# A change to a kernel

A Trainium2 kernel in raw Bass. Each change is traced through the code before it is run; then its result is given, and at the end why.

## The inputs

From the reference program:

~~~python
D_MODEL = 1024
BATCH = 1
SEQ = 1024
DEPTH = 1
DEC_BATCH = 8
DEC_SEQ = 8
PAST_LEN = 256
PAGE_SIZE = 128
H_DIFF = 4
HD_DIFF = 64
W_DIFF = H_DIFF * 2 * HD_DIFF
H_SB = 8
HD_SB = 64
W_SB = H_SB * HD_SB
N_BUCKETS = 32
MAX_DISTANCE = 128
Q_BLOCK = 128
PEER_HEADS = 8
PEER_KEYS = 128
PEER_TOPK = 16
PEER_KD = 128
N_EXPERTS = PEER_KEYS * PEER_KEYS
PEER_BLOCK = 256
EPS = 1e-6
IN_WIDTHS = (W_DIFF, W_DIFF, W_DIFF, W_SB, W_SB, W_SB, D_MODEL, D_MODEL)
W_IN = sum(IN_WIDTHS)
SPLIT_POINTS = tuple(sum(IN_WIDTHS[:i + 1]) for i in range(len(IN_WIDTHS) - 1))
kernel_name = "hybrid_diffattn_stickbreak_peer_step"
_drawn_inputs = setup_inputs
def setup_inputs(seed: int = 0) -> dict:
    key = jax.random.key(seed)
    ks = jax.random.split(key, 24)
    f32 = jnp.float32
    def nrm(k, shape, scale):
        return jax.random.normal(k, shape, f32) * scale
    n_pages = PAST_LEN // PAGE_SIZE
    n_used = DEC_BATCH * n_pages
    n_pool = n_used + (n_used + 3) // 4
    page_table = jax.random.permutation(ks[0], n_pool)[:n_used].reshape(DEC_BATCH, n_pages).astype(jnp.int32)
    return {
        "x_prompt": nrm(ks[1], (BATCH, SEQ, D_MODEL), 1.0),
        "x_sample": nrm(ks[2], (DEC_BATCH, DEC_SEQ, D_MODEL), 1.0),
        "cache_k_diff": nrm(ks[3], (DEPTH, n_pool, PAGE_SIZE, H_DIFF, 2 * HD_DIFF), 1.0),
        "cache_v_diff": nrm(ks[4], (DEPTH, n_pool, PAGE_SIZE, H_DIFF, 2 * HD_DIFF), 1.0),
        "cache_k_sb": nrm(ks[5], (DEPTH, n_pool, PAGE_SIZE, H_SB, HD_SB), 1.0),
        "cache_v_sb": nrm(ks[6], (DEPTH, n_pool, PAGE_SIZE, H_SB, HD_SB), 1.0),
        "page_table": page_table,
        "rel_bias": nrm(ks[7], (N_BUCKETS, H_DIFF), 0.5),
        "norm_mix": 1.0 + nrm(ks[8], (DEPTH, D_MODEL), 0.01),
        "w_in": nrm(ks[9], (DEPTH, D_MODEL, W_IN), D_MODEL ** -0.5),
        "lambda_q1": nrm(ks[10], (DEPTH, HD_DIFF), 0.1),
        "lambda_k1": nrm(ks[11], (DEPTH, HD_DIFF), 0.1),
        "lambda_q2": nrm(ks[12], (DEPTH, HD_DIFF), 0.1),
        "lambda_k2": nrm(ks[13], (DEPTH, HD_DIFF), 0.1),
        "subln_gain": 1.0 + nrm(ks[14], (DEPTH, 2 * HD_DIFF), 0.01),
        "w_proj_diff": nrm(ks[15], (DEPTH, W_DIFF, D_MODEL), W_DIFF ** -0.5),
        "w_proj_sb": nrm(ks[16], (DEPTH, W_SB, D_MODEL), W_SB ** -0.5),
        "w_out": nrm(ks[17], (DEPTH, D_MODEL, D_MODEL), D_MODEL ** -0.5),
        "norm_ffn": 1.0 + nrm(ks[18], (DEPTH, D_MODEL), 0.01),
        "peer_w_query": nrm(ks[19], (DEPTH, D_MODEL, PEER_HEADS * PEER_KD), D_MODEL ** -0.5),
        "peer_sub_keys": nrm(ks[20], (DEPTH, PEER_HEADS, 2, PEER_KEYS, PEER_KD // 2), (PEER_KD // 2) ** -0.5),
        "peer_u": nrm(ks[21], (DEPTH, N_EXPERTS, D_MODEL), D_MODEL ** -0.5),
        "peer_v": nrm(ks[22], (DEPTH, N_EXPERTS, D_MODEL), PEER_HEADS ** -0.5),
        "norm_final": 1.0 + nrm(ks[23], (D_MODEL,), 0.01),
    }
def setup_inputs(seed=0):
    import zlib
    import numpy as np
    out = dict(_drawn_inputs(seed))
    spreads = {}
    factors = {'norm_mix': 3.284,
     'lambda_q1': 6.052,
     'subln_gain': 21.727,
     'norm_ffn': 16.04,
     'norm_final': 33.849}
    for name, (base, spread) in spreads.items():
        noise = np.random.default_rng([zlib.crc32(name.encode()), seed]).standard_normal(out[name].shape)
        drawn = base * np.exp(spread * noise) if base else spread * noise
        out[name] = __import__('jax').numpy.asarray(drawn.astype(out[name].dtype))
    for name, factor in factors.items():
        out[name] = (out[name] * factor).astype(out[name].dtype)
    return out
~~~

## The kernel

This version passes the check below. Parts that the changes do not touch are left out, as marked.

~~~python
from contextlib import ExitStack
import numpy as np
import concourse.bass as bass
from concourse import mybir
F32 = mybir.dt.float32
U32 = mybir.dt.uint32
I32 = mybir.dt.int32
ALU = mybir.AluOpType
ACT = mybir.ActivationFunctionType
AX = mybir.AxisListType.X
ds = bass.ds
P = 128
D = 1024
KD = D // P
NPT = 8
NS = 64
# ... lines 17 to 19 left out
CH = 512
NCH = W_IN // CH
# ... lines 22 to 24 left out
TD = 8
# ... lines 26 to 30 left out
KS = PAST + TD
PH = 8
TK = 16
# ... lines 34 to 40 stand in the diff
ULAG = 6
VLAG = 24
GROUP = 16
JOIN_0 = 2
MERGE_AT = 62
# ... lines 46 to 51 stand in the diff
MAXD = 128
EPS = 1e-6
QA, KA, VA, QB, KB, VB, GA, GB = 0, 512, 1024, 1536, 2048, 2560, 3072, 4096
# ... lines 55 to 70 left out
def mask_rows():
    rows = np.zeros((BUCKETS + 2, HA + 1), np.float32)
    rows[BUCKETS, :] = NEG
    rows[BUCKETS + 1, HA] = NEG
    return rows
def build(nc, a, o):
# ... lines 77 to 80 left out
    def semaphore(name):
        return ctx.enter_context(nc.semaphore(name))
    proj_d = dram("proj_d", (T, W_IN))
    attn_d = dram("attn_d", (NS, D))
    dist_d = dram("dist_d", (HA + 1, LINE))
    slab_d = dram("slab_d", (HA + 1, P, SLAB))
    x_all = [a["x_prompt"].rearrange("b s d -> (b s) d"), a["x_sample"].rearrange("b s d -> (b s) d")]
# ... lines 88 to 90 left out
    with ctx:
        ps = ctx.enter_context(nc.psum_tensor("ps", [P, 8, CH], F32))
        def both(b):
            return ps[:, b:b + 2, :].rearrange("p b c -> p (b c)")
        def keep(name, shape, dt=F32):
            return ctx.enter_context(nc.sbuf_tensor(name, shape, dt))
        ident = keep("ident", [P, P])
        gain_mix = keep("gain_mix", [P, D])
# ... lines 99 to 105 stand in the diff
        val = keep("val", [P, NPT, D])
        gain_ffn = keep("gain_ffn", [P, D])
        gain_fin = keep("gain_fin", [P, D])
        xT_end = keep("xT_end", [P, KD, P + NS])
# ... lines 110 to 118 left out
        def tile_rows(t):
            return slice(t * P, t * P + P) if t < NPT else slice(SEQ, T)
# ... lines 121 to 128 left out
        def b_weights(j):
            return val[:, 3 + j, :].rearrange("p (k c) -> p k c", c=CH)
        def b_out(n):
            return val[:, NPT - 1, n * CH:(n + 1) * CH]
        def b_source(c, j):
            return w_in[:, 2 * j:2 * j + 2, c * CH:(c + 1) * CH]
        def projected(c, t):
            if c in KV_OF:
                rows = tile_rows(t) if t < NPT else slice(0, NS)
                return kv_out[t // NPT][KV_OF[c]][rows, :]
            return proj_d[tile_rows(t), c * CH:(c + 1) * CH]
        with ExitStack() as stage:
            def sb(name, shape, dt=F32):
                return stage.enter_context(nc.sbuf_tensor(name, shape, dt))
# ... lines 143 to 146 left out
            whi = sb("whi", [P, 2, KD, CH])
            wlo = sb("wlo", [P, 2, KD, CH])
            wraw = sb("wraw", [P, NWR, WB, CH])
            pout = sb("pout", [P, 3, CH])
            xin = sb("xin", [P, 2, D])
            xn = [sb("xn", [P, D])[:], val[:, NPT - 1, :]]
            sq = val[:, 2, :]
# ... lines 154 to 190 left out
            s_zero = semaphore("c_zero")
# ... lines 192 to 197 left out
            s_skc = semaphore("c_skc")
# ... lines 199 to 215 left out
            def unit_out(n):
# ... lines 217 to 219 left out
                if n in asked:
                    return gain_fin[:, (c // 3) * CH:(c // 3 + 1) * CH]
                return val[:, t, (c // 3) * CH:(c // 3 + 1) * CH]
            with nc.Block() as block:
                def load_x(sp, t):
                    if t >= 2:
                        sp.wait_ge(s_xn, t - 1)
                    src = x_all[0][t * P:(t + 1) * P, :] if t < NPT else x_all[1]
                    sp.dma_start(xin[0:height(t), t % 2, :], src).then_inc(s_x[t % 2], 16)
                def load_w(sp, n):
# ... lines 230 to 232 left out
                    sp.dma_start(wraw[:, n % NWR], w_in[:, q * WB:(q + 1) * WB, c * CH:(c + 1) * CH]).then_inc(s_w[n % NWR], 16)
                @block.sync
                def _(sp):
# ... lines 236 to 246 left out
                    sp.dma_start(gain_ffn[:], a["norm_ffn"][0:1, :].broadcast_to([P, D])).then_inc(s_gffn, 16)
# ... lines 248 to 254 left out
                def _(pool):
                    pool.memset(ident[:], 0.0).then_inc(s_zero, 1)
                    pool.wait_ge(s_zero, 1)
                    pool.affine_select(out=ident[:], in_=ident[:], compare_op=ALU.not_equal, fill=1.0,
                                       base=0, pattern=[[-1, P]], channel_multiplier=1).then_inc(s_ident, 1)
                    pool.memset(eps_t[:], EPS).then_inc(s_eps, 1)
                    pool.memset(flip[:], 0.0).then_inc(s_flip, 1)
# ... lines 262 to 268 stand in the diff
                    for j in range(NSL):
                        load_climb(pool, j)
                    for n in range(NU):
# ... lines 272 to 286 left out
                def _(dve):
                    def norm(t):
                        rows = height(t)
                        dve.wait_ge(s_rms, t + 1)
                        nc.vector.reciprocal(rstd[0:rows, t:t + 1], rms[0:rows, t:t + 1]).then_inc(s_rstd, 1)
# ... lines 292 to 296 left out
                        nc.vector.scalar_tensor_tensor(out=xn[t % 2][0:rows, :], in0=xin[0:rows, t % 2, :],
                                                       scalar=rstd[0:rows, t:t + 1], in1=gain_mix[0:rows, :],
                                                       op0=ALU.mult, op1=ALU.mult).then_inc(s_xn, 1)
                    def split_x(t):
                        for g in range(2):
                            dst = slice(4 * g, 4 * g + 4), slice(t * P, t * P + P)
                            dve.wait_ge(s_xhi, 2 * t + g + 1)
                            src = ps[:, g, :].rearrange("p (k r) -> p k r", r=P)
                            nc.vector.tensor_tensor(as_f32r(xlo[:, dst[0], dst[1]]), src, xhi[:, dst[0], dst[1]],
                                                    ALU.subtract).then_inc(s_xlo, 1)
                    def split_w(n):
                        c, q = n // 4, n % 4
                        blocks = slice(q * WB, (q + 1) * WB)
# ... lines 310 to 314 left out
                    def take_slab(j):
                        dve.wait_ge(s_flipped, j + 1)
                        nc.vector.tensor_copy(slab[:, j, :], ps[:, 6 + j % 2, :]).then_inc(s_slab, 1)
                    def take_dist():
                        for n in range(2):
                            cols = slice(n * CH, min((n + 1) * CH, LINE))
                            dve.wait_ge(s_dist, n + 1)
# ... lines 322 to 332 stand in the diff
                            nc.vector.tensor_tensor_reduce(out=prod[:, n, :], in0=lams[:, 2 * n, :], in1=lams[:, 2 * n + 1, :],
                                                           scale=1.0, scalar=0.0, op0=ALU.mult, op1=ALU.add,
                                                           accum_out=dots[:, n:n + 1]).then_inc(s_dot, 1)
# ... lines 336 to 366 left out
                def _(act):
                    def root(t):
                        rows = height(t)
                        act.wait_ge(s_x[t % 2], 16 * (t // 2 + 1))
                        nc.scalar.activation(sq[0:rows, :], xin[0:rows, t % 2, :], ACT.Square,
                                             accum_out=ssum[0:rows, t:t + 1]).then_inc(s_sum, 1)
                        act.wait_ge(s_sum, t + 1)
                        act.wait_ge(s_eps, 1)
                        nc.scalar.activation(rms[0:rows, t:t + 1], ssum[0:rows, t:t + 1], ACT.Sqrt,
                                             bias=eps_t[0:rows, :], scale=1.0 / D).then_inc(s_rms, 1)
                    def take_x(t):
                        rows = height(t)
                        for g in range(2):
                            act.wait_ge(s_xT, 2 * t + g + 1)
                            src = ps[:, g, :].rearrange("p (k r) -> p k r", r=P)[:, :, 0:rows]
                            if t < FIRST:
                                nc.scalar.copy(as_f32r(xhi[:, 4 * g:4 * g + 4, t * P:t * P + rows]), src).then_inc(s_xhi, 1)
# ... lines 384 to 391 left out
                    def take(n):
# ... lines 393 to 398 left out
                        nc.scalar.copy(unit_out(n), ps[:, n % 3 + 2, :]).then_inc(s_ev, 1)
                    def take_keys(n):
                        k, c, t = keyed.index(n), n // FIRST, n % FIRST
                        act.wait_ge(s_kT, k + 1)
                        nc.scalar.copy(keyT[:, 4 * (c // 3):4 * (c // 3) + 4, t * P:(t + 1) * P],
                                       ps[:, 5, :].rearrange("p (u r) -> p u r", r=P)).then_inc(s_kTc, 1)
                    act.dma_start(gain_mix[:], a["norm_mix"][0:1, :].broadcast_to([P, D])).then_inc(s_gain, 16)
# ... lines 406 to 438 left out
                def _(pe):
                    def turn_x(t):
                        rows = height(t)
                        pe.wait_ge(s_xn, t + 1)
                        for g in range(2):
# ... lines 444 to 447 left out
                            for k in range(4):
                                kt = 4 * g + k
                                m = nc.tensor.transpose(ps[:, g, k * P:k * P + rows],
                                                        xn[t % 2][0:rows, kt * P:(kt + 1) * P], ident[0:rows, 0:rows])
                            m.then_inc(s_xT, 1)
                    def product(n):
# ... lines 454 to 461 left out
                        for xp, wp in ((xlo, whi), (xhi, wlo), (xhi, whi)):
                            for kt in range(KD):
                                m = nc.tensor.matmul(ps[:, n % 3 + 2, :], as_f32r(xp[:, kt, t * P:(t + 1) * P]),
# ... lines 465 to 467 left out
                    def turn_keys(n):
# ... lines 469 to 472 left out
                        for q in range(4):
                            m = nc.tensor.transpose(ps[:, 5, q * P:(q + 1) * P], unit_out(n)[:, q * P:(q + 1) * P], ident[:])
                        m.then_inc(s_kT, 1)
                    def bias_lines():
                        pe.wait_ge(s_tab, 64)
                        for n in range(2):
                            cols = slice(n * CH, min((n + 1) * CH, LINE))
                            nc.tensor.matmul(ps[0:HA + 1, 6 + n, 0:cols.stop - cols.start], table[:], hot[:, cols],
                                             start=True, stop=True).then_inc(s_dist, 1)
                    def turn_sub_keys():
                        pe.wait_ge(s_dcopy, 2)
                        pe.wait_ge(s_subk, 32)
                        for h in range(PH):
                            nc.tensor.transpose(ps[:, 6 + h // 4, (h % 4) * P:(h % 4 + 1) * P],
                                                subk[:, h].rearrange("n c e -> n (c e)"), ident[:]).then_inc(s_skT, 1)
# ... lines 488 to 494 stand in the diff
                        nc.tensor.matmul(ps[:, 6 + j % 2, :], flip[:], slab[:, j, :], start=True, stop=True).then_inc(s_flipped, 1)
                    pe.wait_ge(s_ident, 1)
# ... lines 497 to 512 left out
        with ExitStack() as stage:
            def sb(name, shape, dt=F32):
                return stage.enter_context(nc.sbuf_tensor(name, shape, dt))
            ring = sb("t_ring", [P, R, D])
            big = sb("t_big", [P, 11, D])
            pTr = sb("t_pTr", [P, KD, P])
# ... lines 519 to 525 stand in the diff
            far = sb("t_far", [P, HA])
            bmask = sb("t_bmask", [P, P])[:]
            z = big[:, 3:5, :]
# ... lines 529 to 536 stand in the diff
            q_sb = big[:, 8, :]
            keys_sb = slots(3, 5)
            left = slots(9, 11)
# ... lines 540 to 552 left out
            top = sb("t_top", [P, 2 * PH, TK])
            topi = sb("t_topi", [P, 2 * PH, TK], U32)
            best = sb("t_best", [P, PH, TK])
            bestj = sb("t_bestj", [P, NSLOT], U32)
            topf, ja, jn = (big[:, 8, n * 2 * NSLOT:(n + 1) * 2 * NSLOT] for n in range(3))
            topf = topf.rearrange("p (h a) -> p h a", a=TK)
            ja, jn = (x.bitcast(U32).rearrange("p (c s) -> p c s", c=2) for x in (ja, jn))
            bits = big[:, 9, :].bitcast(U32).rearrange("p (b s) -> p b s", b=4)
            choice = pick.rearrange("p (s a) -> p s a", a=TK // 2)
            idx = sb("t_idx", [P, 2, NSLOT], U32)
            gexp = sb("t_gexp", [P, PH, TK])
            gsum = sb("t_gsum", [P, PH])
            grec = sb("t_grec", [P, PH])
# ... lines 566 to 589 left out
            s_T = semaphore("t_full")
            s_Tc = semaphore("t_taken")
# ... lines 592 to 595 left out
            s_xin = semaphore("m_xin")
# ... lines 597 to 605 left out
            s_h = semaphore("m_h")
# ... lines 607 to 620 left out
            s_ring = [semaphore(f"e_ring{n}") for n in range(R)]
# ... lines 622 to 866 left out
                    return t, ()
                return t, (sample_pieces if t == NPT else tile_pieces).get(b, ())
            NW = 24
# ... lines 870 to 876 stand in the diff
            kept_first = sum(first == 0 for home, first, last in kept)
            def is_kept(t, n):
                return n < len(kept) and kept[n][1] <= t <= kept[n][2]
            through_ring = [(t, n) for t in range(NPT + 1) for n in range(NW) if not is_kept(t, n)]
            def is_sample(t):
                return t == NPT
# ... lines 883 to 888 left out
            def turned(t, maps):
                return turned_keys(t) + 2 + maps * groups(t)
            def turned_all(t, of_merge):
                return turned(t, 12) + of_merge
            def tile(t):
                return slice(t * P, t * P + P)
            def out_rows(t):
                return NS if is_sample(t) else P
            HALVES = ((0, slice(0, NS)), (1, slice(NS, P)))
            def xn_of(t):
                return kpage[:, 0, :] if is_sample(t) else xn_sb[:]
            def scores_of(t, hf):
                kw = width(t)
                return ps[:, 2 + hf, 0:kw] if kw <= CH else both(2)[:, 0:kw]
            def z_of(u):
                return rest if u < HA and u % 2 else z
            def sync_attend(sp, t):
                kw = width(t)
                if t >= FIRST:
                    if t >= 3:
                        sp.wait_ge(s_rmsy, t - 2)
                    if t > FIRST:
                        sp.wait_ge(s_T, turned_keys(t - 1))
                    for n, c in enumerate((1, 4)):
                        sp.wait_ge(*stored(c, t))
                        sp.dma_start(key_rows[:, n * CH:(n + 1) * CH], projected(c, t)).then_inc(s_kin, 16)
# ... lines 915 to 920 left out
                    for n, c in enumerate((2, 5)):
                        sp.wait_ge(*stored(c, t))
                        sp.dma_start(val[:, t, n * CH:(n + 1) * CH], projected(c, t)).then_inc(s_v, 16)
                if t:
                    sp.wait_ge(s_T, turned_all(t - 1, 2))
                if t == 1:
                    sp.dma_start(gain_fin[:], a["norm_final"].rearrange("(o d) -> o d", o=1).broadcast_to([P, D])).then_inc(s_gfin, 16)
                for n, col in enumerate((QA, QB) if t else ()):
                    if t >= FIRST:
                        sp.wait_ge(*stored(3 * n, t))
                    sp.dma_start(o_sb[:, n * CH:(n + 1) * CH], proj_d[tile(t), col:col + CH]).then_inc(s_qin, 16)
                if t == 0:
                    for u in range(HA):
                        sp.dma_start(near[:, u, :], slab_d[u, :, SLAB - 2 * P:SLAB]).then_inc(s_bias, 16)
# ... lines 935 to 942 stand in the diff
                if t >= FIRST:
                    for c in (6, 7, 8, 9):
                        sp.wait_ge(*stored(c, t))
# ... lines 946 to 953 left out
            def sync_kept(sp, first):
                for n, (home, since, until) in enumerate(kept):
# ... lines 956 to 958 left out
                            src = src.rearrange("p (u r) -> p u r", r=P)
                        sp.dma_start(home, src).then_inc(s_wkept, 16)
# ... lines 961 to 966 stand in the diff
                    load = through_ring.index((t, n))
                    if load >= 4 and through_ring[load - 4][0] == t:
                        sp.wait_ge(s_wu, t * NW + through_ring[load - 4][1] + 1)
                    sp.dma_start(wring[:, load % 4, :], weights_of(n)).then_inc(s_wr[load % 4], 16)
            def sync_finish(sp, e):
                dst = y_out[1] if is_sample(e) else y_out[0][tile(e), :]
                sp.wait_ge(s_y_out, e + 1)
                sp.dma_start(dst, acc[0:out_rows(e), e % 2, :]).then_inc(s_yst, 16)
            def sync_sample(sp):
                sp.dma_start(pages[:], a["page_table"].rearrange("(o b) g -> o (b g)", o=1)).then_inc(d_pt, 16)
                sp.wait_ge(s_Oc, NPT * 2)
                for n, (c0, c1) in enumerate(((0, 3), (1, 4))):
                    sp.dma_start(qk[:, n, 0:CH], projected(c0, NPT)).then_inc(d_qk, 16)
                    sp.dma_start(qk[:, n, CH:D], projected(c1, NPT)).then_inc(d_qk, 16)
                sp.wait_ge(d_pt, 16)
                def load(b, which, done):
                    for g in range(PAGES):
                        page = sp.value_load(pages[0:1, b * PAGES + g:b * PAGES + g + 1], min_val=0, max_val=last_page)
                        for n in range(2):
                            dst = kpage[:, g, :] if which == 0 else vpage[:, b % 2, g, :]
                            sp.dma_start(dst[:, n * CH:(n + 1) * CH],
# ... lines 988 to 992 left out
                def load_values(b):
# ... lines 994 to 996 left out
                    for n, c in enumerate((2, 5)):
                        sp.dma_start(vnew[:, b % 2, n * CH:(n + 1) * CH],
# ... lines 999 to 1007 left out
                for b in range(NB_DEC):
# ... lines 1009 to 1011 left out
                    rows = slice(b * TD, (b + 1) * TD)
                    for h in range(HA):
                        sp.dma_start(attn_d[rows, h * P:(h + 1) * P],
                                     oa[h * TD:(h + 1) * TD, h * P:(h + 1) * P]).then_inc(d_store, 16)
                    for h in range(HB):
                        sp.dma_start(attn_d[rows, CH + h * 64:CH + (h + 1) * 64],
# ... lines 1018 to 1020 left out
                    if b == 3:
                        sync_finish(sp, NPT - 2)
                        for _half, to in HALVES:
                            sp.dma_start(x_sb[to, :], x_all[1]).then_inc(s_xin, 16)
                            sp.dma_start(gates[to, :], proj_d[SEQ:T, GA:W_IN]).then_inc(s_gin, 16)
                sp.wait_ge(d_store, 16 * NB_DEC * (HA + HB))
                for _half, to in HALVES:
                    sp.dma_start(o_sb[to, :], attn_d[:, :]).then_inc(s_oin, 16)
# ... lines 1029 to 1040 left out
            def pool_gather(pool, table, kind, e, s):
                g = place[kind, e, s]
                if g >= R:
                    pool.wait_ge(*done_with(g - R))
                pool.indirect_dma_start(row(kind, e, s), None, table,
                                        bass.IndirectOffsetOnAxis(ap=idx[:, e % 2, s:s + 1], axis=0)).then_inc(s_ring[g % R], 16)
# ... lines 1047 to 1057 left out
            pe_T = Count(s_T)
# ... lines 1059 to 1069 left out
            def pe_scores(pe, t, u, hf):
# ... lines 1071 to 1085 left out
                for c in range(0, kw, CH):
                    wide = min(CH, kw - c)
# ... lines 1088 to 1090 left out
            def pe_values(pe, t, u, hf):
# ... lines 1092 to 1098 left out
                for kb in range(t + 1):
                    m = nc.tensor.matmul(ps[:, 7, col:col + wide], pTr[:, kb, :],
# ... lines 1101 to 1103 left out
            def pe_product(pe, t, first, blocks, k0, k1):
                for k in range(k0, k1):
                    w = first + k - blocks[0]
                    if is_kept(t, w):
                        pe.wait_ge(s_wkept, 16 * (kept_first if w < kept_first else len(kept)))
                        block = kept[w][0]
# ... lines 1110 to 1113 left out
                    for c in range(2):
                        half = block[:, 4 * c:4 * c + 4, :] if len(block.shape) == 3 else block[:, c * CH:(c + 1) * CH]
                        m = nc.tensor.matmul(ps[:, 2 + c, :], pTr[:, k, :], half,
                                             start=(k == blocks[0]), stop=(k == blocks[1] - 1))
                    m.then_inc(s_wu, 1)
            def pe_piece(pe, t, kind, *which):
# ... lines 1120 to 1124 left out
                elif kind == "queries":
                    if t:
                        pe.wait_ge(s_qin, t * 32)
                    pe_four(pe, o_sb if t else gain_fin, which[0])
# ... lines 1129 to 1139 left out
                elif kind == "turn_o":
                    if is_sample(t):
# ... lines 1142 to 1145 left out
                    pe_rows(pe, o_sb)
                elif kind == "branch_a":
                    if which[0] == 0:
                        pe.wait_ge(s_Tc, pe_T.value)
                        if is_sample(t):
# ... lines 1151 to 1159 left out
                elif kind == "turn_m":
                    pe.wait_ge(s_m, t + 1)
                    pe_rows(pe, mixed)
# ... lines 1163 to 1175 left out
                    pe_rows(pe, q_sb)
                elif kind == "key_scores":
                    if which[0] == 0:
# ... lines 1179 to 1187 stand in the diff
                    pe.wait_ge(s_scc, 2 * NPT)
                    pe.wait_ge(s_Tc, pe_T.value)
                    pe.wait_ge(d_qk, 64)
                    for n in range(2):
                        for u in range(KD):
                            m = nc.tensor.transpose(ps[:, 4 + n, u * NS:(u + 1) * NS], qk[:, n, u * P:(u + 1) * P], ident[0:NS, 0:NS])
# ... lines 1194 to 1198 left out
                elif kind == "d_scores":
# ... lines 1200 to 1206 left out
                    for u in range(KD):
                        m = nc.tensor.matmul(ps[:, 4, 0:KS], qblk_flat[:, u * P:(u + 1) * P], kT[:, u, :],
                                             start=(u == 0), stop=(u == KD - 1))
                    m.then_inc(d_S, 1)
                elif kind == "d_turn":
# ... lines 1212 to 1216 left out
                    for c, kc in enumerate(KC):
                        m = nc.tensor.transpose(ps[0:kc, 5, c * P:(c + 1) * P], dec_prob[:, c * P:c * P + kc], ident[:])
                    m.then_inc(d_T, 1)
                elif kind == "d_value":
# ... lines 1221 to 1225 left out
                    for c, kc in enumerate(KC):
                        v = vpage[:, b % 2, c, :] if c < PAGES else vnew[:, b % 2, :]
                        nc.tensor.matmul(ps[0:HA * TD, 6, :], pd[0:kc, c, :], v[0:kc, 0:CH], start=(c == 0), stop=(c == 2))
                    for c, kc in enumerate(KC):
                        v = vpage[:, b % 2, c, :] if c < PAGES else vnew[:, b % 2, :]
                        m = nc.tensor.matmul(ps[0:HB * TD, 7, :], pT[0:kc, c, 64:P], v[0:kc, CH:D], start=(c == 0), stop=(c == 2))
                    m.then_inc(d_O, 1)
            def pe_keys(pe, b, g):
                pe.wait_ge(d_page, 64 * (b + 1))
                for j in range(2):
                    if 4 * b + 2 * g + j >= 2:
                        pe.wait_ge(d_kTc, 4 * b + 2 * g + j - 1)
                    for k in range(4):
                        u = 4 * j + k
                        m = nc.tensor.transpose(ps[:, 2 + j, k * P:(k + 1) * P], kpage[:, g, u * P:(u + 1) * P], ident[:])
                    m.then_inc(d_kT, 1)
            def pe_quarter(pe, n):
# ... lines 1243 to 1252 left out
                for k in range(2):
                    m = nc.tensor.matmul(ps[0:height(t), bank_of(unit), :], xT_of(t, 2 * j + k, 2 * j + k + 1)[:, 0, :],
                                         b_weights(j)[:, k, :], start=(j == 0 and k == 0), stop=(j == 3 and k == 1))
                m.then_inc(s_bq, 1)
            def pe_add(pe, e, s):
# ... lines 1258 to 1265 left out
                ends = v_place[e, s] + 1 == v_ends(e, False) and not is_sample(e)
                for c in range(2):
                    m = nc.tensor.matmul(ps[0:n, c, :], diag[:, v_place[e, s] % NDG, 0:n], row("v", e, s)[:, c * CH:(c + 1) * CH],
                                         start=v_first(e, s), stop=ends)
                m.then_inc(s_sum, 1)
            def pe_program(pe):
# ... lines 1272 to 1281 left out
                for c in range(2):
                    m = nc.tensor.matmul(ps[0:NS, c, :], fold[:], acc[:, NPT % 2, c * CH:(c + 1) * CH], start=False, stop=True)
                m.then_inc(s_folded, 1)
            act_T = Count(s_Tc)
            def act_take(act, dst):
                act.wait_ge(s_T, act_T.value + 1)
# ... lines 1288 to 1292 left out
            def act_piece(act, t, kind, *which):
# ... lines 1294 to 1303 left out
                elif kind == "take_queries":
# ... lines 1305 to 1307 left out
                    act.wait_ge(s_T, act_T.value + 1)
                    src = ps[:, 6, :].rearrange("p (u r) -> p u r", r=P)
# ... lines 1310 to 1316 left out
                elif kind == "break":
# ... lines 1318 to 1325 left out
                    act.wait_ge(s_T, turned(t, 2 + hf + 1 if u == HA else HA + 2 * (u - HA) - 1 + hf))
                    nc.scalar.activation(prob[:, hf, 0:kw], scores_of(t, hf), ACT.Sigmoid).then_inc(s_zc[hf], 1)
                elif kind == "take_turn":
                    blocks = range(4 * which[2], min(4 * which[2] + 4, t + 1))
                    if blocks:
                        act_take(act, pTr[:, blocks[0]:blocks[-1] + 1, :])
                elif kind == "o_a":
                    act.wait_ge(s_PV, t * 12 + 4)
                    act.wait_ge(s_pA, t * 4 + HA)
                    for h in range(HA):
                        m = nc.scalar.activation(o_sb[:, h * P:(h + 1) * P], ps[:, 7, h * P:(h + 1) * P], ACT.Copy,
# ... lines 1337 to 1340 left out
                elif kind == "o_b":
                    act.wait_ge(s_PV, t * 12 + 12)
                    nc.scalar.copy(o_sb[:, CH:D], ps[:, 7, :]).then_inc(s_Oc, 1)
# ... lines 1344 to 1346 left out
                elif kind == "gates":
                    act.wait_ge(s_gin, t * 16 + (32 if is_sample(t) else 16))
# ... lines 1349 to 1351 left out
                elif kind == "residual":
                    act.wait_ge(s_h, t + 1)
                    nc.scalar.activation(sq, acc[:, t % 2, :], ACT.Square, accum_out=ssx[:]).then_inc(s_ssx, 1)
                    act.wait_ge(s_ssx, t + 1)
                    nc.scalar.activation(rmsx[:], ssx[:], ACT.Sqrt, bias=eps_t[:], scale=1.0 / D).then_inc(s_rmsx, 1)
                elif kind == "take_q":
                    act.wait_ge(s_wu, t * NW + 24)
                    nc.scalar.copy(q_sb, both(2)[:, :]).then_inc(s_qc, 1)
                elif kind == "key_scores":
                    act.wait_ge(s_sc, 2 * t + which[0] + 1)
                    nc.scalar.copy(keys_sb[:, which[0] * D:(which[0] + 1) * D], both(2)[:, :]).then_inc(s_scc, 1)
                elif kind == "pair_1":
                    act.wait_ge(s_ids, t + 1)
                    lists = topf.rearrange("p (h c) a -> p h c a", c=2)
                    for c in range(2):
                        m = nc.scalar.copy(choice[:, c * NSLOT:(c + 1) * NSLOT, :].rearrange("p (h k) a -> p h k a", k=TK),
                                           lists[:, :, c, 0:TK // 2].unsqueeze(2).broadcast_to([P, PH, TK, TK // 2]))
# ... lines 1369 to 1372 left out
                elif kind == "d_start":
                    act.wait_ge(d_qT, 1)
                    nc.scalar.activation(qT[:], ps[:, 4, :].rearrange("p (u r) -> p u r", r=NS), ACT.Copy, scale=0.125).then_inc(d_qTc, 1)
                    act.wait_ge(d_qT, 2)
                    nc.scalar.copy(knT[:], ps[:, 5, :].rearrange("p (u r) -> p u r", r=NS)).then_inc(d_qTc, 1)
# ... lines 1378 to 1390 left out
                    nc.scalar.activation(dec_exp[A], dec_scores[A], ACT.Exp, bias=dec_nm[A, :], accum_out=dec_l[A, :]).then_inc(d_act, 1)
                elif kind == "d_turn":
                    b = which[0]
# ... lines 1394 to 1400 stand in the diff
                m.then_inc(s_ssh, 1)
                act.wait_ge(s_ssh, t + 1)
                nc.scalar.activation(rmsh[:], ssh[:], ACT.Sqrt, bias=eps_t[:], scale=1.0 / P).then_inc(s_rmsh, 1)
            def act_keys(act, b, g):
                if b and g == 0:
                    act.wait_ge(d_S, b)
                for j in range(2):
                    act.wait_ge(d_kT, 4 * b + 2 * g + j + 1)
                    nc.scalar.copy(kT[:, 4 * j:4 * j + 4, g * P:(g + 1) * P],
                                   ps[:, 2 + j, :].rearrange("p (u r) -> p u r", r=P)).then_inc(d_kTc, 1)
                if g == 1:
                    nc.scalar.copy(kT[:, :, PAST:KS], knT[:, :, b * TD:(b + 1) * TD]).then_inc(d_knew, 1)
            def act_quarter(act, n):
# ... lines 1414 to 1419 left out
                if j == 3:
# ... lines 1421 to 1423 left out
                    nc.scalar.copy(b_out(unit % 2)[0:height(t)], ps[0:height(t), bank_of(unit), :]).then_inc(s_bev, 1)
# ... lines 1425 to 1430 left out
            def act_diag(act, e, s):
# ... lines 1432 to 1434 left out
                if v_first(e, s) and is_sample(e):
# ... lines 1436 to 1438 left out
                unit = fold if is_sample(e) else ident
                nc.scalar.activation(diag[:, k % NDG, 0:out_rows(e)], unit[:], ACT.Copy,
                                     scale=wgt[:, e % 2, s:s + 1]).then_inc(s_diag, 1)
            def act_program(act):
                for beat in range(LAST_BEAT):
                    turn, b = divmod(beat, BEATS)
                    if b == ULAG and 1 <= turn <= NPT + 1 and turn != NPT:
# ... lines 1446 to 1449 left out
                        nc.scalar.copy(both(4)[:, :], xn_of(e)).then_inc(s_xps, 1)
# ... lines 1451 to 1466 left out
            def act_gelu(act, e, g):
                cols = slice(g * GROUP, (g + 1) * GROUP)
# ... lines 1469 to 1472 left out
            def act_finish(act, e):
                n = out_rows(e)
                if is_sample(e):
                    src = both(0)[0:n, :]
# ... lines 1477 to 1482 left out
                nc.scalar.activation(rmsy[0:n, :], ssy[0:n, :], ACT.Sqrt, bias=eps_t[0:n, :], scale=1.0 / D).then_inc(s_rmsy, 1)
# ... lines 1484 to 1515 left out
            def dve_map(dve, t, u):
# ... lines 1517 to 1522 left out
                if u >= 2:
                    dve.wait_ge(s_T, turned(t, u - 1))
                elif t:
                    dve.wait_ge(s_T, turned_all(t - 1, 8))
                linked(dve)
                nc.vector.scalar_tensor_tensor(out=prob[:, u % 2, 0:kw], in0=z_of(u)[:, 1, 0:kw], scalar=rl2[:, u:u + 1],
                                               in1=z_of(u)[:, 0, 0:kw], op0=ALU.mult, op1=ALU.add).then_inc(s_pA, 1)
# ... lines 1530 to 1536 stand in the diff
                lc = [left[:, i * NPAIR:(i + 1) * NPAIR] for i in range(PH)]
                sel = choice[:, :, 0].rearrange("p (c s) -> p c s", c=2)
# ... lines 1539 to 1560 left out
                elif kind == "scale_o":
# ... lines 1562 to 1564 left out
                    for h in range(HA):
                        cols = slice(h * P, (h + 1) * P)
                        m = nc.vector.scalar_tensor_tensor(out=o_sb[:, cols], in0=o_sb[:, cols], scalar=rsh[:, h:h + 1],
                                                           in1=gain_sub[:], op0=ALU.mult, op1=ALU.mult)
                    m.then_inc(s_On, 1)
                elif kind == "mix_a":
                    dve.wait_ge(s_sig, t + 1)
                    dve.wait_ge(s_wu, t * NW + 4)
                    nc.vector.tensor_tensor(mixed, both(2)[:, :], gates[:, 0:D], ALU.mult).then_inc(s_mix, 1)
                elif kind == "mix_b":
                    dve.wait_ge(s_wu, t * NW + 8)
                    nc.vector.tensor_tensor(gates[:, D:2 * D], both(2)[:, :], gates[:, D:2 * D], ALU.mult).then_inc(s_mix, 1)
                    dve.wait_ge(s_mix, 3 * t + 2)
                    nc.vector.tensor_tensor(mixed, mixed, gates[:, D:2 * D], ALU.add).then_inc(s_mix, 1)
                    dve.wait_ge(s_mix, 3 * t + 3)
                    dve.sem_inc(s_m, 1)
                elif kind == "residual":
                    dve.wait_ge(s_wu, t * NW + 16)
                    dve.wait_ge(s_xin, t * 16 + (32 if is_sample(t) else 16))
                    if t >= 2:
                        dve.wait_ge(s_yst, 16 * (t - 1))
                    nc.vector.tensor_tensor(h_row, both(2)[:, :], x_sb, ALU.add).then_inc(s_h, 1)
# ... lines 1587 to 1594 left out
                elif kind == "key":
# ... lines 1596 to 1599 left out
                    for i in range(4 * q, 4 * q + 4):
                        if k == 0:
                            m = nc.vector.max(top[:, i, 0:8], sc[i])
                        elif k == 1:
                            m = nc.vector.match_replace(lf[i], top[:, i, 0:8], sc[i], LOWEST)
                        elif k == 2:
                            m = nc.vector.max_index(topi[:, i, 0:8], top[:, i, 0:8], sc[i])
# ... lines 1607 to 1611 left out
                elif kind == "pair_1":
# ... lines 1613 to 1615 left out
                    nc.vector.tensor_tensor(pairs[:, :, 0:LONG * TK].rearrange("p h (k a) -> p h k a", a=TK),
                                            halves[:, :, 0, 0:LONG].unsqueeze(3).broadcast_to([P, PH, LONG, TK]),
                                            halves[:, :, 1, :].unsqueeze(2).broadcast_to([P, PH, LONG, TK]), ALU.add)
                    chain(nc.vector.tensor_tensor(pairs[:, :, LONG * TK:].rearrange("p h (k a) -> p h k a", a=LONG),
                                                  halves[:, :, 0, LONG:].unsqueeze(3).broadcast_to([P, PH, TK - LONG, LONG]),
                                                  halves[:, :, 1, 0:LONG].unsqueeze(2).broadcast_to([P, PH, TK - LONG, LONG]),
# ... lines 1622 to 1718 left out
                elif kind == "d_take":
# ... lines 1720 to 1723 left out
                    nc.vector.tensor_tensor(dec_scores, ps[:, 4, 0:KS], dec_mask, ALU.add).then_inc(d_Sr, 1)
# ... lines 1725 to 1742 left out
                elif kind == "d_turn":
                    b = which[0]
                    dve.wait_ge(d_Tc, b + 1)
                    nc.vector.tensor_copy(pT[0:TD, 2, :], ps[0:TD, 5, 2 * P:3 * P]).then_inc(d_new, 1)
# ... lines 1747 to 1753 left out
                elif kind == "d_o":
# ... lines 1755 to 1758 left out
                    nc.vector.tensor_copy(oa, ps[0:HA * TD, 6, :]).then_inc(d_Oc, 1)
                    nc.vector.tensor_copy(ob, ps[0:HB * TD, 7, :]).then_inc(d_Oc, 1)
            def dve_queries(dve, b):
                if b:
                    dve.wait_ge(d_S, b)
                for half in range(2):
                    rows = slice(64 * half, 64 * half + 64)
                    nc.vector.tensor_copy(qblk[rows, :, half * TD:(half + 1) * TD],
                                          qT[rows, :, b * TD:(b + 1) * TD]).then_inc(d_blk, 1)
# ... lines 1768 to 1775 left out
            def dve_add(dve, e, s):
                total = acc[:, e % 2, :]
                if s == 0:
                    dve.wait_ge(s_h, e + 1)
# ... lines 1780 to 1800 left out
            def dve_join(dve, e):
# ... lines 1802 to 1804 left out
                nc.vector.tensor_tensor(total, both(0)[:, :], total, ALU.add).then_inc(s_yc, 1)
# ... lines 1806 to 1871 left out
~~~

## The check

Each version is built for the chip and then run in the instruction-level simulator with its race detector on. The run must end, and the outputs must be finite and agree with the reference within bounds. A version can fail by a data race, a semaphore race, a deadlock, NaN or inf, wrong values, a read of memory that it has not written, or a refusal by the build. The simulator fills memory that was never written with NaN and refuses most reads of bytes that still belong to an earlier tile.

## Change 1, to the kernel above

~~~diff
--- before.py
+++ after.py
@@ -34,7 +34,7 @@
 NSLOT = PH * TK
 LONG = 4
 NPAIR = LONG * TK + (TK - LONG) * LONG
-R = 9
+R = 8
 NDG = 6
 DIAG_AHEAD = 4
 BEATS = 128
@@ -46,6 +46,7 @@
 PE_GAPS = (65, 68, 74, 75, 81)
 KEYS_AT = 85
 TURNED_EARLY = 3
+NKEPT = 3
 FIRST = 2
 KV_OF = {1: 0, 2: 1, 4: 2, 5: 3}
 BUCKETS = 32
@@ -99,7 +100,7 @@
         gain_sub = keep("gain_sub", [P, P])
         neg_lam = keep("neg_lam", [P, 1])
         eps_t = keep("eps_t", [P, 1])
-        subkT = keep("subkT", [P, PH, 2 * P])
+        subkT = keep("subkT", [P, PH, P])
         half_scale = keep("half_scale", [P, 2])
         aside = keep("aside", [P, 8])
         keyT = keep("keyT", [P, KD, SEQ])
@@ -262,7 +263,6 @@
                     pool.wait_ge(s_flip, 1)
                     pool.affine_select(out=flip[:], in_=flip[:], compare_op=ALU.not_equal, fill=1.0,
                                        base=1 - P, pattern=[[1, P]], channel_multiplier=1).then_inc(s_flip, 1)
-                    pool.memset(subkT[:], 0.0).then_inc(s_zero, 1)
                     pool.wait_ge(s_dcopy, 2)
                     pool.dma_start(dist_d[:, :], dist).then_inc(s_store, 16)
                     pool.wait_ge(s_store, 16)
@@ -322,11 +322,7 @@
                             nc.vector.tensor_copy(dist[:, cols], ps[0:HA + 1, 6 + n, 0:cols.stop - cols.start]).then_inc(s_dcopy, 1)
                     def take_sub_keys():
                         dve.wait_ge(s_skT, PH)
-                        dve.wait_ge(s_zero, 2)
-                        for half in range(2):
-                            rows = slice(64 * half, 64 * half + 64)
-                            nc.vector.tensor_copy(subkT[rows, :, half * P:(half + 1) * P],
-                                                  both(6)[rows, :].rearrange("p (h n) -> p h n", n=P)).then_inc(s_skc, 1)
+                        nc.vector.tensor_copy(subkT[:], both(6).rearrange("p (h n) -> p h n", n=P)).then_inc(s_skc, 1)
                     def lam_dots():
                         dve.wait_ge(s_lam, 64)
                         for n in range(2):
@@ -488,7 +484,7 @@
                     def flip_rows(j):
                         if j == 0:
                             pe.wait_ge(s_flip, 2)
-                            pe.wait_ge(s_skc, 2)
+                            pe.wait_ge(s_skc, 1)
                             pe.wait_ge(s_climb, 16 * NSL)
                         if j >= 2:
                             pe.wait_ge(s_slab, j - 1)
@@ -519,7 +515,7 @@
             o_sb = sb("t_o_sb", [P, D])
             xn_sb = sb("t_xn_sb", [P, D])
             acc = sb("t_acc", [P, 2, D])
-            wkept = sb("t_wkept", [P, D])
+            wkept = sb("t_wkept", [P, NKEPT, D])
             def slots(n, m):
                 return big[:, n:m, :].rearrange("p a c -> p (a c)")
             near = big[:, 1, :].rearrange("p (u c) -> p u c", u=HA)
@@ -529,8 +525,7 @@
             rest = big[:, 5:7, :]
             prob = big[:, 7:9, :]
             qz = slots(9, 11).rearrange("p (u m r) -> p u m r", m=2, r=P)
-            x_sb = big[:, 0, :]
-            sq = big[:, 8, :]
+            sq = x_sb = big[:, 8, :]
             wring = big[:, 3:7, :]
             mixed = big[:, 7, :]
             gates = slots(9, 11)
@@ -870,7 +865,8 @@
             def columns(t):
                 return keyT[:, :, t * P:(t + 1) * P]
             KEPT_LATE = 3
-            kept = [(wkept[:], 0, NPT), (big[:, 2, :], 0, NPT),
+            kept = [(wkept[:, n, :], 0, NPT) for n in range(NKEPT)] + [(big[:, n, :], 0, NPT) for n in (0, 2)]
+            kept += [
                     (xT_end[:].rearrange("p k c -> p (k c)")[:, 0:D], KEPT_LATE, NPT)]
             for t in (7, 6, 5):
                 kept += [(val[:, t, :], KEPT_LATE, t - 1), (columns(t), KEPT_LATE, t - 1)]
@@ -935,8 +931,6 @@
                     sp.dma_start(far[:], a["rel_bias"][BUCKETS - 1:BUCKETS, :].broadcast_to([P, HA])).then_inc(s_bias, 16)
                     sp.dma_start(bmask, slab_d[HA, :, SLAB - P:SLAB]).then_inc(s_bias, 16)
                     sync_kept(sp, 0)
-                sp.wait_ge(s_h, t)
-                sp.dma_start(x_sb, x_all[0][tile(t), :]).then_inc(s_xin, 16)
                 if t >= 2:
                     sync_finish(sp, t - 2)
                 sp.wait_ge(s_S[1], t * 8 + 8)
@@ -961,6 +955,8 @@
             def sync_weights(sp, t):
                 if not is_sample(t):
                     sp.wait_ge(s_w, t * 8 + 8)
+                    sp.wait_ge(s_T, turned(t, 12))
+                    sp.dma_start(x_sb, x_all[0][tile(t), :]).then_inc(s_xin, 16)
                 for n in range(NW):
                     if is_kept(t, n):
                         continue
@@ -1179,9 +1175,10 @@
                         pe.wait_ge(s_Tc, pe_T.value)
                     else:
                         pe.wait_ge(s_scc, 2 * t + 1)
-                    for h in range(4):
-                        m = nc.tensor.matmul(both(2)[:, h * 2 * P:(h + 1) * 2 * P], pTr[:, 4 * which[0] + h, :],
-                                             subkT[:, 4 * which[0] + h, :], start=True, stop=True)
+                    for n in range(8):
+                        h, rows = 4 * which[0] + n // 2, slice(64 * (n % 2), 64 * (n % 2) + 64)
+                        m = nc.tensor.matmul(ps[:, 2 + n % 2, (n // 2) * P:(n // 2 + 1) * P], pTr[rows, h, :], subkT[rows, h, :],
+                                             start=True, stop=True)
                     m.then_inc(s_sc, 1)
                 elif kind == "d_start":
                     pe.wait_ge(*dots_done(NPT - 2))
@@ -1394,7 +1391,7 @@
                     act.wait_ge(d_T, b + 1)
                     nc.scalar.copy(pT[:, 0:2, :], ps[:, 5, 0:2 * P].rearrange("p (c r) -> p c r", r=P)).then_inc(d_Tc, 1)
             def act_norm_o(act, t):
-                squares = sq[:, 0:CH] if is_sample(t) else o_sb[:, CH:D]
+                squares = mixed[:, 0:CH] if is_sample(t) else o_sb[:, CH:D]
                 for h in range(HA):
                     cols = slice(h * P, (h + 1) * P)
                     m = nc.scalar.activation(squares[:, cols], o_sb[:, cols], ACT.Square, accum_out=ssh[:, h:h + 1])
@@ -1530,7 +1527,7 @@
             def dve_piece(dve, t, kind, *which):
                 kw = 0 if is_sample(t) else width(t)
                 h_row = acc[:, t % 2, :]
-                sc = [keys_sb[:, i * P:(i + 1) * P] for i in range(2 * PH)]
+                sc = [keys_sb[:, n * P:(n + 1) * P] for n in (8 * (h // 4) + 4 * c + h % 4 for h in range(PH) for c in range(2))]
                 lf = [left[:, i * P:(i + 1) * P] for i in range(2 * PH)]
                 pairs = cand[:, 0:PH * NPAIR].rearrange("p (h c) -> p h c", c=NPAIR)
                 cd = [cand[:, i * NPAIR:(i + 1) * NPAIR] for i in range(PH)]
~~~

### Trace

1. The diff, hunk by hunk.
- `R` 9 to 8: gather ring slots and `s_ring`.
- `NKEPT = 3`: new name.
- `subkT` becomes `[P, PH, P]`.
- The Pool memset of `subkT` and its second `s_zero` increment go.
- `take_sub_keys`: one full copy, one `s_skc`, no wait for `s_zero` 2.
- `flip_rows` waits for `s_skc` 1.
- `wkept` becomes `[P, NKEPT, D]`.
- `x_sb` moves from `big[:, 0]` to `big[:, 8]`, sharing with `sq`.
- `kept`: three `wkept` rows plus `big` 0 and 2.
- The `x_sb` load leaves `sync_attend`, with its `s_h` wait, and goes to `sync_weights` behind `s_T`.
- `key_scores`: eight 64-row matmuls into banks 2 and 3.
- Sample squares go to `mixed`.
- `sc` is reindexed.

2. Space, per partition: `R` gives back 4096 bytes, `subkT` 8 × 128 × 4 = 4096, and `wkept` takes 2 × 4096 = 8192 more. In the second stage the net is 0. In the first stage only `subkT` changes, a saving.

3. Is every byte of `subkT` written without the memset? `nc.vector.tensor_copy(subkT[:], both(6).rearrange("p (h n) -> p h n", n=P))` covers 128 partitions × 8 × 128. The transposes put head h at bank 6 + h // 4, columns (h % 4) × 128, so flat column h × 128, matching `(h n)`. `dve.wait_ge(s_skT, PH)` covers all 8. Partitions are `(c e)`: c = 0 in rows 0–63, c = 1 in 64–127. The old copy placed the same halves.

4. Counts: `s_zero` reaches 1, and `pool.wait_ge(s_zero, 1)` needs 1; the printed wait for 2 was removed with the memset. `s_skc` reaches 1 and `flip_rows` now needs 1. No other wait on either is printed. PE still overwrites bank 6 only after the single copy that reads both banks.

5. The new matmuls, `which[0]` = 0. n = 0: h = 0, rows 0:64, bank 2, columns 0:128. n = 1: h = 0, rows 64:128, bank 3, columns 0:128. n = 4: h = 2, bank 2, columns 256:384. n = 7: h = 3, rows 64:128, bank 3, columns 384:512. For `which[0]` = 1, h runs 4 to 7. Both operands start at the same partition, 0 or 64, which is a legal row tile. Each output is 128 fp32, inside one bank.

6. Do two row tiles meet in one PSUM bank? The Trainium skill's PSUM page says different row tiles may not write the same bank at once. Rows 0:64 always go to bank 2 and rows 64:128 always to bank 3, because `2 + n % 2` and `64 * (n % 2)` move together.

7. Does `start=True` spoil earlier columns? That PSUM page says it clears bits, not data, and each product is finished in one matmul, so nothing accumulates onto cleared bits. Only the last matmul increments `s_sc`. The TensorE page states that matmuls start and complete in program order, so bank 2 is finished too. The second trip waits `s_scc` 2t + 1, after ACT copied both banks.

8. Layout: ACT copies trip w to `keys_sb` columns w × 1024. Head h, half c sits at block 8(h // 4) + 4c + h % 4. `sc` iterates h then c, so list entry 2h + c is that block: i = 0 → 0, i = 1 → 4, i = 2 → 1, i = 9 (h 4, c 1) → 12, i = 15 → 15. `top[:, i]` keeps its order, (h c), as `lists` expects. Entries i < 8 stay in the first 1024 columns, so a wait for the first trip still suffices for the first two quarters. The comprehension's names are local.

9. `kept`: three `wkept`, `big` 0, `big` 2, `xT_end`, then six: 12 entries. `kept_first` = 5. Tile 0 waits for 80, which are the five loads of `sync_kept(sp, 0)`. The other seven are issued at first = 3 and complete 192 = 16 × 12. Homes n = 7, 9, 11 are the three-dimensional `columns(t)`; the matmul tests `len(block.shape) == 3`. The new homes are two-dimensional [P, D].

10. Weight ring: tiles 0–2 send 19 blocks, n = 5..23; tile 3 sends 12; tile 7, with all six late homes expired, sends 18. `through_ring`, the slot and the reuse wait are recomputed from `is_kept`. Tile 0, load 4 is n = 9 and waits s_wu 0 + 5 + 1 = 6, the use of n = 5. Counts agree.

11. Does anything write `big[:, 0]` after the kept load? Printed aliases are `near` 1, `z` 3:5, `rest` 5:7, `prob` 7:9, `wring` 3:7, `mixed` 7, `gates` and `qz` 9:11, `topf`/`ja`/`jn` 8, `bits` 9. None takes 0. Lines 540 to 552, with other aliases, are left out.

12. `x_sb` on slot 8 is the sharpest question, because `prob[:, 1]` lives there. The load waits `s_T` for `turned(t, 12)`: all twelve maps transposed, so all probabilities are read, and their writers precede the transposes. The squares of `act_norm_o` are in `o_sb` and `mixed` is slot 7, so slot 8 is free until the residual. The add reads `x_sb` after `s_xin` t × 16 + 16 and increments `s_h`; ACT writes `sq` only after `act.wait_ge(s_h, t + 1)`. Then `q_sb` and `topf` reuse the slot. The old `s_h` wait is subsumed: prob of tile t follows tile t − 1's use of slot 8.

13. Can the new wait hang? SP holds tile t's weights until the last transpose; the weights serve `branch_a` and later, after the attention pieces. No printed attention piece needs a tile-t weight. The queries load is already issued in `sync_attend`. No cycle appears.

14. Sample: SP loads `x_sb` at b = 3, beside `gates` in 9:11, behind the stores of decode outputs, whose DVE `d_o` follows tile 7's selection on that in-order queue. The finish target 8 × 16 + 32 equals the eight tile loads plus two. Squares would now destroy x, hence `mixed`; `mix_a` writes it only after branch products, which follow the scaled o. Any decode aliases of slots 7 and 8 are left out.

15. `R` = 8: `pool_gather` waits `done_with(g - R)`, and slot and semaphore use `R` as well. For g = 8 the wait is for gather 0's consumer. A hang would need a consumer to need g while gather g − 8 is still unconsumed behind it; `place` and the order of beats are left out, so this is only a small residual risk.

16. No printed line yields a fault. The riskiest new access is the DMA into `big[:, 8]`, closed by `sp.wait_ge(s_T, turned(t, 12))` on one side and `act.wait_ge(s_h, t + 1)` on the other; the unseen aliases and the gather order carry the remaining doubt. The forecast is a pass.

Verdict before the run: it passes the check (chance of passing: 79 in 100).

### Result

The version passed the check. It also gave the right result on a Trainium2 chip.

## Why change 1 passed

A near version failed with a data race:

~~~text
PsumBankConflict: PSUM bank conflict (core 0): PE WRITE(ps) and the earlier PE WRITE(ps) both use PSUM bank 2, partitions 0-31, and nothing orders them: the earlier instruction is PE instruction #786 and engine PE is only synchronized with PE instructions through #785. PSUM collision: two Tensor Engine matmuls from different row tiles (stationary operands at SBUF partitions 0 and 64, tiling mode 64x128) write the same PSUM bank quadrant (partitions 0-127 and 0-127) without ordering. The PE array runs different row tiles of one tiling mode concurrently; on trn2 this is NRT error 1004 (PSUM_COLLISION) at 4 or more fp32 columns per matmul and silently wrong sums at 1-2 columns.
[cut]
~~~

From that version to this one:

~~~diff
--- before.py
+++ after.py
@@ -1178,5 +1178,5 @@
                     for n in range(8):
                         h, rows = 4 * which[0] + n // 2, slice(64 * (n % 2), 64 * (n % 2) + 64)
-                        m = nc.tensor.matmul(both(2)[:, n * P:(n + 1) * P], pTr[rows, h, :], subkT[rows, h, :],
+                        m = nc.tensor.matmul(ps[:, 2 + n % 2, (n // 2) * P:(n // 2 + 1) * P], pTr[rows, h, :], subkT[rows, h, :],
                                              start=True, stop=True)
                     m.then_inc(s_sc, 1)
@@ -1528,5 +1528,5 @@
                 kw = 0 if is_sample(t) else width(t)
                 h_row = acc[:, t % 2, :]
-                sc = [keys_sb[:, i * P:(i + 1) * P] for i in range(2 * PH)]
+                sc = [keys_sb[:, n * P:(n + 1) * P] for n in (8 * (h // 4) + 4 * c + h % 4 for h in range(PH) for c in range(2))]
                 lf = [left[:, i * P:(i + 1) * P] for i in range(2 * PH)]
                 pairs = cand[:, 0:PH * NPAIR].rearrange("p (h c) -> p h c", c=NPAIR)
~~~

The easiest place to break was splitting one 128-row product per head into two 64-row products. `rows` alternates between SBUF partitions 0 and 64, so consecutive matmuls use different row tiles.

The Trainium skill's PSUM page states the deciding rule, and the message repeats it: different row tiles of one tiling mode may not write the same PSUM bank quadrant at once, since the array runs them concurrently.

The near version wrote `both(2)[:, n * P:(n + 1) * P]`. There n = 0 and n = 1 lie in bank 2 with stationary operands at partitions 0 and 64, and nothing orders them. The message names bank 2 and those partitions; that its pair is n = 0 and n = 1 of the first trip is likely, as it prints no n.

The passing line writes `ps[:, 2 + n % 2, (n // 2) * P:(n // 2 + 1) * P]`. The parity that picks the rows also picks the bank: rows 0:64 always go to bank 2, rows 64:128 to bank 3. The second trip waits for `s_scc` at 2t + 1, after ACT copied both banks.

That address change moves each half's scores, so `8 * (h // 4) + 4 * c + h % 4` in `sc` must follow it. With the old `sc` the halves would be paired wrongly (not run). Here the index finds each block, and the simulator and the chip both gave right results.

The trace in hindsight. Step 6 decided it: it put the question of two row tiles in one bank and closed it with `2 + n % 2` moving together with `64 * (n % 2)`. Step 8 closed the matching layout; its indices 0, 4, 1, 12 and 15 recount correctly.

No step's conclusion is false here. Step 11's list of printed aliases is incomplete: `q_sb` and `sq`/`x_sb` (8), `keys_sb` (3:5) and `left` (9:11) are printed too, and none takes 0. Step 10's "all six late homes" means the `val` and `columns` homes; `xT_end`, the seventh late one, stays, and the count of 18 is right.

Steps 11, 14 and 15 rested partly on left-out lines: other aliases of `big`, the waits before the decode stores and the DVE order, and `place` with the gather beats. The pass shows no fault from them in this run: `big[:, 0]` as a kept home, `x_sb` on slot 8 and `R = 8` all held, though the unseen orderings stay unread.

To carry over. When a matmul is split into row tiles at different SBUF start partitions, check that different row tiles that may run together do not write the same PSUM bank quadrant, and that the reader's index follows the new output layout.
